# A change to a kernel

A Trainium2 kernel in raw Bass. Each change is traced through the code before it is run; then its result is given, and at the end why.

## The inputs

From the reference program:

~~~python
D_MODEL = 1024
BATCH = 1
SEQ = 512
DEPTH = 2
A_HEADS = 4
A_DK = 128
A_DV = 128
A_KD = A_HEADS * A_DK
A_WIDTH = A_HEADS * A_DV
A_CHUNK = 64
B_Q_HEADS = 8
B_KV_HEADS = 2
B_HEAD_DIM = 64
B_WIDTH = B_Q_HEADS * B_HEAD_DIM
B_KV_WIDTH = B_KV_HEADS * B_HEAD_DIM
WINDOW = 128
ROPE_DIM = B_HEAD_DIM // 4
ROPE_THETA = 500000.0
AB_IN_WIDTH = 2 * A_KD + 2 * A_WIDTH + B_WIDTH + 2 * B_KV_WIDTH
AB_OUT_WIDTH = A_WIDTH + B_WIDTH
POOL_WINDOWS = (2, 4, 8, 16)
POOL_GROUPS = 4
POOL_GROUP = D_MODEL // POOL_GROUPS
D_FF = 2816
CONV_WIDTH = 3
N_EVEN = (DEPTH + 1) // 2
N_ODD = DEPTH // 2
ALPHA = (2.0 * DEPTH) ** 0.25
BETA = (8.0 * DEPTH) ** -0.25
LN_EPS = 1e-5
RMS_EPS = 1e-6
F32 = jnp.float32
CTX_LEN = 256
GRID_W = 64
N_EVEN_2 = (DEPTH + 1) // 2
N_ODD_2 = DEPTH // 2
N_MOD = 6
EPS = 1e-6
MIX_WIDTH = D_MODEL
FOURIER_WIDTH = MIX_WIDTH // 2
FOURIER_GROUPS = 4
FOURIER_GROUP_DIM = FOURIER_WIDTH // FOURIER_GROUPS
GLA_HEADS = 4
GLA_DV = GLA_VAL_WIDTH // GLA_HEADS
def setup_inputs(seed=0):
    out = dict(first_inputs(seed))
    for name, value in second_inputs(seed + 1).items():
        if name != "x":
            out[name + "_2"] = value
    return out
def setup_inputs(seed=0):
    import zlib
    import numpy as np
    out = dict(_drawn_inputs(seed))
    spreads = {}
    factors = {'hgrn_norm_g': 8.0,
     'attn_sinks': 8.0,
     'pool_scale': 8.0,
     'ffn_conv_b': 8.0,
     'g_norm_mix_2': 3.739,
     'g_norm_ffn_2': 3.175,
     'g_norm_final_2': 2.723,
     'g_gla_out_2': 7.183,
     'g_q_2': 8.0,
     'g_k_2': 8.0,
     'b_ffn_conv_2': 3.739}
    for name, (base, spread) in spreads.items():
        noise = np.random.default_rng([zlib.crc32(name.encode()), seed]).standard_normal(out[name].shape)
        drawn = base * np.exp(spread * noise) if base else spread * noise
        out[name] = __import__('jax').numpy.asarray(drawn.astype(out[name].dtype))
    for name, factor in factors.items():
        out[name] = (out[name] * factor).astype(out[name].dtype)
    return out
~~~

## The kernel

This version passes the check below. Parts that the changes do not touch are left out, as marked.

~~~python
from contextlib import ExitStack
import itertools
import numpy as np
import concourse.bass as bass
from concourse import mybir
F32 = mybir.dt.float32
F32R = mybir.dt.float32r
I32 = mybir.dt.int32
U8 = mybir.dt.uint8
ALU = mybir.AluOpType
ACT = mybir.ActivationFunctionType
AX = mybir.AxisListType
# ... lines 13 to 38 left out
PORTIONS = ((0, 8), (8, 16), (16, 22))
# ... lines 40 to 50 left out
def _order():
# ... lines 52 to 66 left out
    for n, (first, end) in enumerate(PORTIONS):
        run(("up", 1, 0, n), "up10", 2 * first, 2 * (end - first))
        run(("down", 1, 0, n), f"down10_{n}", 0, KD, end - first)
# ... lines 70 to 97 left out
def bank_release(g):
    before = g - 4 if in_four(g) else buffer_before(g)
    return () if before is None or before < 0 else (RELEASE[before],)
# ... lines 101 to 118 left out
    def seen(self, name, key=None):
        return self.sem(name), self.table[name, key] if self.table else 1
# ... lines 121 to 133 left out
        self.tick, self.seen, self.made = signals.tick, signals.seen, signals.made
# ... lines 135 to 340 left out
def dve_add(k, g, f, tokens, gates):
    dve = k.nc.vector
    dve.wait_ge(*k.seen("product", g))
    for t0, tn, bank in segments(tokens):
        x = k.x[:, f, t0:t0 + tn]
        last = dve.scalar_tensor_tensor(x, k.ps[:, product_bank(g, bank), 0:tn], gates[bank], x, ALU.mult, ALU.add)
# ... lines 347 to 356 left out
def _spread(jobs, weights):
    slots, total, done, n, before = [], sum(weights), 0, 0, 0
    work = sum(len(j.vectors) for j in jobs)
    for w in weights:
        before += w
        first = n
        while n < len(jobs) and done + len(jobs[n].vectors) <= work * before / total + 1e-9:
            done += len(jobs[n].vectors)
# ... lines 365 to 389 left out
def dve_job(k, jobs, n):
# ... lines 391 to 395 left out
    if len(job.vectors) == 2:
        if n >= 2:
            dve.wait_ge(*k.seen("mods", jobs[n - 2].key))
        dve.tensor_tensor_reduce(k.m_term[n % 2][:, :], w, k.c_act[:, 1, :], 1.0, bias, ALU.mult, ALU.add, column(1)
# ... lines 400 to 404 left out
    dve.tensor_tensor_reduce(w, w, vector, 1.0, bias, ALU.mult, ALU.add, column(last)).then_inc(*k.tick("mods", job.key))
# ... lines 406 to 470 left out
def dve_shift(k, f):
    dve = k.nc.vector
    dve.wait_ge(*k.seen("shift_summed", f))
    dve.tensor_tensor(k.mod(0, 0, 0, f), shift_sum(k, f), k.col("ada_b", f), ALU.add).then_inc(*k.tick("mods", START[2 * f + 1].key))
def dve_start(k):
    dve = k.nc.vector
    dve.wait_ge(*k.seen("small", "first"))
    for name in ("ada_b", "mod_b"):
        scales = k.col(name, 0, 2 * NMOD).rearrange("p (l m f) -> p l m f", l=2, m=6)[:, :, 1::3, :]
        last = dve.tensor_scalar(scales, scales, 1.0, None, ALU.add)
# ... lines 481 to 648 left out
def dve_table(k, i):
# ... lines 650 to 657 left out
    dve.tensor_scalar(turns, ang, float(1.0 / TWO_PI), quarter, ALU.mult, ALU.add).then_inc(*step(0))
    dve.wait_ge(*k.seen("table_dve", (i, 0)))
    dve.tensor_scalar(turns, turns, 12582912.0, -12582912.0, ALU.add, ALU.add).then_inc(*step(1))
    src = ang
    for n, part in enumerate((6.28125, 0.0019350051879882812, 3.0199159819e-07)):
        dve.wait_ge(*k.seen("table_dve", (i, 1 + n)))
        dve.scalar_tensor_tensor(dst, turns, -part, src, ALU.mult, ALU.add).then_inc(*step(2 + n))
        src = dst
    dve.wait_ge(*k.seen("table_dve", (i, 4)))
    dve.tensor_scalar(dst, dst, quarter * TWO_PI, 3.1415925, ALU.add, ALU.min).then_inc(*step(5))
# ... lines 668 to 736 left out
def pe_scores(k, label, i, lhs, rhs, units, steps, some=(0, 1, 2)):
    pe, wide, groups = k.nc.tensor, is_wide(steps, i), score_groups(steps, i, len(units))
    before = i - 1 if i else None
    for g, (first, second, n) in enumerate(groups):
# ... lines 741 to 744 left out
        elif before is not None and is_wide(steps, before) and wide:
            pe.wait_ge(*k.seen("att", (label, before, g if g + 2 >= len(groups) else g + 2)))
        elif before is not None:
            pe.wait_ge(*k.seen("att", (label, before, len(score_groups(steps, before, len(units))) - 1 if wide or is_wide(steps, before) else g)))
# ... lines 749 to 913 left out
def dve_hg_gates(k, step):
# ... lines 915 to 921 left out
    elif step == 1:
# ... lines 923 to 929 left out
        dve.tensor_scalar(one_less, raw, -1.0, 1.0, ALU.mult, ALU.add).then_inc(*k.tick("hg_lb", 4))
    else:
# ... lines 932 to 935 left out
        for h in range(4):
            at = slice(h * LAT, (h + 1) * LAT)
            dve.tensor_scalar(kk[:, at], kk[:, at], one_less[:, h:h + 1], None, ALU.mult)
            last = dve.tensor_scalar(f[:, at], f[:, at], one_less[:, h:h + 1], raw[:, h:h + 1], ALU.mult, ALU.add)
        last.then_inc(*k.tick("hg_k"))
def dve_hg_logs(k):
# ... lines 942 to 945 left out
    for h in range(4):
        at = slice(h * LAT, (h + 1) * LAT)
        last = dve.tensor_tensor_scan(b[:, at], k.mean[:, :], f[:, at], 0.0, ALU.mult, ALU.add)
# ... lines 949 to 977 left out
def dve_hg_states(k):
# ... lines 979 to 982 left out
    for c in range(1, NC - 1):
        dve.wait_ge(*k.seen("state_add", ("h", c)))
        dve.wait_ge(*k.seen("state", ("h", c)))
        for h in range(H):
            last = dve.scalar_tensor_tensor(state[:, h, c + 1, :], state[:, h, c, :], k.mean[:, h * NC + c:h * NC + c + 1],
                                            k.ps[:, state_bank(c), h * P:(h + 1) * P], ALU.mult, ALU.add)
# ... lines 989 to 1016 left out
def dve_wa_rope(k, j):
# ... lines 1018 to 1025 left out
    dve.tensor_tensor(x, x, k.turned1, ALU.add).then_inc(*k.tick("roped", (j, "sum")))
# ... lines 1027 to 1154 left out
def dve_wa_maxima(k, n):
# ... lines 1156 to 1160 left out
    for heads, banks in pieces:
        got = k.ps[:, banks, :].rearrange("p b (i k) -> p (b i) k", k=nk)
        last = dve.scalar_tensor_tensor(sn[:, heads, :], got, 64 ** -0.5, mask.to_broadcast([P, heads.stop - heads.start, nk]), ALU.mult, ALU.add)
# ... lines 1164 to 1171 left out
def dve_wa_probs(k, n):
# ... lines 1173 to 1175 left out
    dve.tensor_tensor(rs, rs, es, ALU.add).then_inc(*k.tick("wa_dve", (n, 4)))
# ... lines 1177 to 1201 left out
def dve_sum_x(k, st, f):
# ... lines 1203 to 1208 left out
    dve.tensor_tensor(total, st_value(k, st, 0)[0] if f == 1 else total, x, ALU.add).then_inc(*k.tick("sum_x", (st, f)))
def dve_sum_squares(k, st, f):
# ... lines 1211 to 1216 left out
    dve.tensor_tensor(squares, st_value(k, st, 0)[1] if f == 1 else squares, q, ALU.add).then_inc(*k.tick("summing", (st, f)))
# ... lines 1218 to 1286 left out
def dve_residual(k, base, tokens, gates, st, slots=None, x_ready=None, ahead=0):
    for n in range(KD + 1):
        if n == 1 and x_ready:
            k.nc.vector.wait_ge(*k.seen(*x_ready))
        if n:
            dve_add(k, base + n - 1, n - 1, tokens, gates(n - 1))
# ... lines 1293 to 1308 left out
def act_norm(k, which, split=None):
# ... lines 1310 to 1339 left out
def dve_coefficients1(k, layer, m, which, mods):
# ... lines 1341 to 1352 left out
    dve.tensor_tensor(b, b, shift, ALU.add).then_inc(*k.tick("coef", (which, 1)))
def dve_norm(k, which, split=None):
# ... lines 1355 to 1451 left out
def dve_ffn(k, block, layer, tokens, gates, x_ready, st, coefficients, aside=None):
    for half in range(2):
# ... lines 1454 to 1465 left out
        if half:
            coefficients()
            dve_residual(k, base, tokens, gates, st, slots)
        for n in range(0 if half else KD):
# ... lines 1470 to 1474 left out
            if n:
                dve_add(k, base + n - 1, n - 1, tokens, gates(n - 1))
            for j in slots[n] if slots else ():
                dve_job(k, FFN_JOBS, j)
        if not half:
            dve_add(k, base + KD - 1, KD - 1, tokens, gates(KD - 1))
def dve_up(k, block, layer, half, tokens, n):
    dve, f, g, j, part = k.nc.vector, k.ffns[block, layer], BASE["up", block, layer, half] + n, n // 2, n % 2
    skip, key = TALL - tokens, (block, layer, half, j)
    if part == 0 or block == 1:
        taps, _ = ffn_taps(k, block, layer, half, j, part)
        dve.wait_ge(*k.seen("centre", g))
        for i, (d, w) in enumerate(taps[1:]):
            if i:
                dve.wait_ge(*k.seen("tap", g))
            for t0, tn, bank in segments(tokens):
                lo, hi = max(d, 0), tn + min(d, 0)
                o = f["conv"][part][:, t0 - skip + lo:t0 - skip + hi]
                last = dve.scalar_tensor_tensor(o, k.ps[:, product_bank(g, bank), lo - d:hi - d], w, o, ALU.mult, ALU.add)
# ... lines 1494 to 1515 left out
def pool_scaled(k):
    pool = k.nc.gpsimd
    for f in range(KD):
        x = k.x[:, f, LATS]
        pool.wait_ge(*k.seen("modulated", (("ln", 1), f)))
        pool.tensor_scalar(x, x, k.coef[:, 2, 1, f:f + 1], k.coef[:, 3, 1, f:f + 1], ALU.mult, ALU.add).then_inc(*k.tick("pool_scaled", f))
# ... lines 1522 to 1541 left out
    last.then_inc(*k.tick("product", tile))
# ... lines 1543 to 1640 left out
def dve_pool_add(k, f):
# ... lines 1642 to 1644 left out
    dve.scalar_tensor_tensor(x, k.ps[:, pooled_bank(f), :], k.pgate[:, f:f + 1], x, ALU.mult, ALU.add).then_inc(*k.tick(*pool_added(f)))
# ... lines 1646 to 1737 left out
def dve_coefficients2(k, i, layer, m, which, segs=(0, 1)):
# ... lines 1739 to 1767 left out
def dve_rms_low(k, i, tokens, f, banks):
# ... lines 1769 to 1772 left out
    for t0, tn, bank in segments(tokens):
        if bank in banks:
            ts = slice(t0, t0 + tn)
            dve.wait_ge(*k.seen("h_hi", rms_part(i, f, bank)))
            dve.scalar_tensor_tensor(k.h_lo[:, f, ts], u[:, ts], k.coef[:, 1, bank, f:f + 1], k.h_hi[:, f, ts].bitcast(F32), ALU.add, ALU.subtract
# ... lines 1778 to 1804 left out
def dve_context(k, n):
    dve, total = k.nc.vector, k.sum1[:, 1, CONTEXT]
    if n == 2 or 4 <= n < 2 + KD:
# ... lines 1808 to 1811 left out
        dve.tensor_tensor(total, k.tmp[0][:, CONTEXT] if f == 1 else total, k.tmp[f % 2][:, CONTEXT], ALU.add).then_inc(*k.tick("context_sum", f))
# ... lines 1813 to 1931 left out
def dve_fo_fold(k, g):
# ... lines 1933 to 1938 left out
    for n, (t0, tn, _) in enumerate(FOLDED):
# ... lines 1940 to 1942 left out
        last = dve.scalar_tensor_tensor(left, left, 2.0, u[:, t0 + tn - 1:t0 + half:-1], ALU.mult, ALU.add)
# ... lines 1944 to 2098 left out
def dve_gl_gates(k, d):
# ... lines 2100 to 2106 left out
    for f in range(2):
        at = slice(f * TALL, (f + 1) * TALL)
        last = dve.tensor_tensor_scan(e[:, at], k.rstd[:, :], loga[:, at], 0.0, ALU.mult, ALU.add)
# ... lines 2110 to 2113 left out
    else:
        dve.tensor_tensor(e, e, loga, ALU.subtract).then_inc(*k.tick("gl_back", 0))
        dve.wait_ge(*k.seen("gl_back", 0))
        dve.tensor_tensor(k.gends[:, 1, :].unsqueeze(2), n3(e)[:, :, CHUNK - 1:CHUNK], n3(loga)[:, :, CHUNK - 1:CHUNK], ALU.add
# ... lines 2118 to 2183 left out
def pe_gl_states(k, h0):
    pe, (e0, e1), state = k.nc.tensor, gl_views(k)[2], gl_views(k)[4]
# ... lines 2186 to 2191 left out
    for h, c, d in adds:
        rows = slice((h % 2) * 64, (h % 2) * 64 + 64)
        last = pe.matmul(gl_mixed(k, h)[:, c * P:(c + 1) * P], state[rows, d, f * NC2 + c, :],
                         (e0, e1)[d][rows, f * TALL + c * CHUNK:f * TALL + (c + 1) * CHUNK], start=False, stop=(h, c, d) in ends.values())
# ... lines 2196 to 2216 left out
def act_gl_decays(k):
    act, (e0, e1), s16, steps = k.nc.scalar, gl_views(k)[2], 1.0 / 16.0, len(GL_STEPS)
# ... lines 2219 to 2221 left out
    act.activation(gl_decayed_keys(k, 1), e1, ACT.Exp, scale=s16).then_inc(*k.tick("kd_decay", ("g", 1)))
# ... lines 2223 to 2226 left out
    act.activation(e1, e1, ACT.Exp, scale=s16).then_inc(*k.tick("q_decay", ("g", 1)))
# ... lines 2228 to 2266 left out
def dve_gl_first(k):
    dve, (_, kk, (e0, e1), doubled, _) = k.nc.vector, gl_views(k)
# ... lines 2269 to 2274 left out
def dve_gl_args(k, level):
    dve, (e0, e1), half = k.nc.vector, gl_views(k)[2], 1 << level
    keys, queries, b0, b1 = (runs(a, 2 * half) for a in (*gl_pair(k, level), e0, e1))
    left, right = slice(0, half), slice(half, 2 * half)
    mid0, mid1 = (part(b, slice(m, m + 1)).to_broadcast([*keys.shape[:-1], half]) for b, m in ((b0, half - 1), (b1, half)))
    dve.tensor_tensor(part(keys, left), mid0, part(b0, left), ALU.subtract)
    dve.tensor_tensor(part(queries, right), part(b0, right), mid0, ALU.subtract)
    dve.tensor_tensor(part(keys, right), part(b1, right), mid1, ALU.subtract)
    dve.tensor_tensor(part(queries, left), mid1, part(b1, left), ALU.subtract).then_inc(*k.tick("decay_arg", ("g", level)))
def dve_gl_level(k, i, copies_first):
    dve = k.nc.vector
    if i == 0:
        dve.wait_ge(*k.seen("zeroed", "g"))
    if copies_first:
        dve_scores(k, "g", i, k.gatt, k.gmasks, 24, GL_STEPS, (0, 1))
    if i < len(GL_STEPS):
        dve_gl_decayed(k, i)
    if not copies_first:
        dve_scores(k, "g", i, k.gatt, k.gmasks, 24, GL_STEPS, (0, 1))
def dve_gl_decayed(k, level):
    dve, (q, kk, _, _, _) = k.nc.vector, gl_views(k)
    keys, queries = gl_pair(k, level)
    dve.wait_ge(*k.seen("decay", ("g", level)))
    dve.tensor_tensor(keys, keys, kk, ALU.mult)
    dve.tensor_tensor(queries, queries, q, ALU.mult).then_inc(*k.tick("decayed", ("g", level)))
def dve_gl_rest(k, i):
    dve_scores(k, "g", i, k.gatt, k.gmasks, 24, GL_STEPS, (2,))
    if i + 1 < len(GL_STEPS):
        dve_gl_args(k, i + 1)
def dve_gl_decays(k):
    dve, (q, kk, (e0, e1), _, _), steps = k.nc.vector, gl_views(k), len(GL_STEPS)
    v3 = lambda a: a.rearrange("p (n c) -> p n c", c=CHUNK)
    wide = lambda a: a.unsqueeze(2).to_broadcast([P, 2 * NC2, CHUNK])
    kd0, kd1 = (gl_decayed_keys(k, d) for d in range(2))
    dve.wait_ge(*k.seen("kd_decay", ("g", 1)))
    dve.tensor_tensor(kd1, kd1, kk, ALU.mult).then_inc(*k.tick("kd", ("g", 1)))
    dve.tensor_tensor(v3(kd0), wide(k.gends[:, 0, :]), v3(e0), ALU.subtract).then_inc(*k.tick("kd_arg", "g"))
    dve.tensor_tensor(v3(e1), wide(k.gends[:, 1, :]), v3(e1), ALU.subtract).then_inc(*k.tick("q_arg"))
    dve.wait_ge(*k.seen("kd_decay", ("g", 0)))
    dve.tensor_tensor(kd0, kd0, kk, ALU.mult).then_inc(*k.tick("kd", ("g", 0)))
    dve.wait_ge(*k.seen("q_decay", ("g", 0)))
    dve.tensor_tensor(e0, e0, q, ALU.mult)
    dve.wait_ge(*k.seen("q_decay", ("g", 1)))
    dve.tensor_tensor(e1, e1, q, ALU.mult).then_inc(*k.tick("q_decayed", "g"))
def dve_gla(k):
    dve = k.nc.vector
    dve.wait_ge(*k.seen("q_decayed", "g"))
    dve.wait_ge(*k.seen("end_decay", "g"))
    dve_gl_states(k, 1)
    dve_fo_low(k, 0)
    dve_fo_low(k, 1)
    dve_gl_states(k, 0)
    dve_fo_low(k, 2)
    dve_fo_low(k, 3)
    dve_split(k, BASE["out2"] + 1)
    for h in range(4):
        o = gl_head(k, h)
        dve.wait_ge(*k.seen("root", ("g", h)))
        dve.scalar_tensor_tensor(o, o, k.col("ggla", h), gl_roots(k), ALU.mult, ALU.mult).then_inc(*k.tick("normed", ("g", h)))
        dve.wait_ge(*k.seen("normed", ("g", h)))
        dve.wait_ge(*k.seen("gl_silu", min(h, 1)))
        dve.tensor_tensor(o, o, k.silu(h), ALU.mult).then_inc(*k.tick("value", ("gla", 4 + h)))
        if h:
            dve_low(k, "gla", 4 + h - 1, slice(0, TALL), gl_head(k, h - 1))
    dve_low(k, "gla", 7, slice(0, TALL), gl_head(k, 3))
def dve_gl_states(k, d):
    dve, state = k.nc.vector, gl_views(k)[4]
    for n in range(NC2 - 1):
        c, nxt, (bank, half) = GL_ORDER[d][n], GL_ORDER[d][n + 1], gl_add_place(d, n)
        dve.wait_ge(*k.seen("state_add", ("g", d, min(n | 1, NC2 - 2))))
        if n:
            dve.wait_ge(*k.seen("state", ("g", d, n)))
        for f in range(2):
            new, add = state[:, d, f * NC2 + nxt, :], k.ps[:, bank, half * 256 + f * P:half * 256 + (f + 1) * P]
            if n:
                at = f * NC2 + c
                last = dve.scalar_tensor_tensor(new, state[:, d, at, :], k.gexp[:, d, at:at + 1], add, ALU.mult, ALU.add)
            else:
                last = dve.tensor_copy(new, add)
        last.then_inc(*k.tick("state", ("g", d, n + 1)))
EARLY, LATE = slice(0, HALF_T), slice(HALF_T, TALL)
# ... lines 2356 to 2362 stand in the diff
    return end - first
def product_of(q):
    p, m = divmod(q, len(PRODUCTS))
    return p, {2: 3, 3: 2}.get(m, m) if p == 0 else m
def fold_product(n, q):
    down = BASE["down", 1, 0, n]
    return ("product", {STEPS - 3: down + KD - 2, STEPS - 1: down + KD - 1}.get(q, ("fold", n, q)))
def slot_free(n, q):
    down = BASE["down", 1, 0, n]
    before = [i for i in range(q) if SLOT_OF[i] == SLOT_OF[q]]
    if before:
        return fold_product(n, before[-1])
    return "product", down - 2 if SLOT_OF[q] < 3 else down - 1
def fold_bank(p, role):
    return {"A": (4, 0), "E": (5, 1), "B": (6, 7)}[role][p % 2]
def row_tile(k, n, p, row):
    g = BASE["down", 1, 0, n] + 2 * p + row
    if row and p % 2:
        return k.w_other, "loaded1", g
    return k.w_raw[g % 2], f"w_load{g % 2}", g
def quad(k, n, p, name):
    row, column, width = int(name[1]) - 1, int(name[2]) - 1, count_of(n) // 2 * P
    return row_tile(k, n, p, row)[0][:, column * width:(column + 1) * width]
def row_loaded(k, n, p, row):
    _, name, g = row_tile(k, n, p, row)
    return k.seen(name, g)
def added(n, p, what):
    down = BASE["down", 1, 0, n]
    return ("taken", {"e2": down + 2 * p, "a4": down + 2 * p + 1}.get(what, ("fold", n, p, what)))
ADDED = ("a1", "e1", "a2", "b", "a3", "e2", "a4")
def sp_row(k, n, p, row):
    sp, down = k.nc.sync, BASE["down", 1, 0, n]
    tile, name, g = row_tile(k, n, p, row)
    if row == 0 and p == 0:
        sp.wait_ge(*k.seen("w_lo", down - 2))
    elif row == 0:
        sp.wait_ge(*k.seen("folded", ("S4", n, p - 1)))
        sp.wait_ge(*k.seen("w_lo", ("fold", n, 7 * (p - 1) + (3 if p > 1 else 2))))
    elif p == 0:
        sp.wait_ge(*k.seen("w_lo", down - 1))
    elif p == 1:
        sp.wait_ge(*k.seen("gated", down - 1))
    else:
        sp.wait_ge(*k.seen("w_lo", ("fold", n, 7 * (p - 2) + 6)))
    kt = count_of(n)
    sp.dma_start(tile[:, 0:kt * P], k.ins[f"down10_{n}"][2 * p + row, :, :]).then_inc(*k.tick(name, g, 16))
def sp_after_fold(k, n, i):
    g = BASE["down", 1, 0, n] + KD + i
    sp, (name, tile, kt) = k.nc.sync, ORDER[g]
    if i == 0:
        sp.wait_ge(*k.seen("folded", ("S4", n, 3)))
        sp.wait_ge(*k.seen("w_lo", ("fold", n, 24)))
    else:
        sp.wait_ge(*k.seen("w_lo", ("fold", n, 20)))
    sp.dma_start(k.w_raw[g % 2][:, 0:kt * P], k.ins[name][tile, :, :]).then_inc(*k.tick(f"w_load{g % 2}", g, 16))
def sp_fold(k):
    for n in range(len(PORTIONS)):
        up = BASE["up", 1, 0, n]
        for t in range(2 if n else 3, 2 * count_of(n)):
            sp_fetch(k, up + t)
        for p, row in ((0, 0), (0, 1), (1, 1), (1, 0), (2, 1), (2, 0), (3, 1), (3, 0)):
            sp_row(k, n, p, row)
        for i in range(2):
            sp_after_fold(k, n, i)
    sp_fetch(k, QKV + 2)
def pe_fold_product(k, n, q, part=None, first=True, last=True):
    pe, pairs, (p, m) = k.nc.tensor, count_of(n) // 2, product_of(q)
    _, operand, role = PRODUCTS[m]
    down = BASE["down", 1, 0, n]
    if first:
        pe.wait_ge(*k.seen("w_lo", ("fold", n, q)))
        if m == 0 and p >= 2:
            pe.wait_ge(*k.seen(*added(n, p - 2, "a4")))
        if m == 0 and p == 1:
            pe.wait_ge(*k.seen("taken", down - 1))
        if m in (2, 4, 5, 6):
            pe.wait_ge(*k.seen(*added(n, p, {2: "a1", 4: "a2", 5: "e1", 6: "a3"}[m])))
    o = OPERANDS.index(operand)
    wh, wl = k.slot_hi[SLOT_OF[q]], k.slot_lo[SLOT_OF[q]]
    for i in range(pairs) if part is None else part:
        if p == 0 and i == pairs - 1:
            pe.wait_ge(*k.seen("g_lo", (1, 0, PORTIONS[n][1] - 1 - (operand in ("B11", "T1")), operand if operand[0] == "T" else "B")))
        th, tl = k.comb_hi[i][:, o, :], k.comb_lo[i][:, o, :]
        ah, al = wh[:, i * P:(i + 1) * P], wl[:, i * P:(i + 1) * P]
        for turn, (a, b) in enumerate(((ah, th), (ah, tl), (al, th))):
            op = pe.matmul(k.ps[:, fold_bank(p, role), 0:HALF_T], a, b, start=m in (0, 1, 3) and i == 0 and turn == 0,
                           stop=i == pairs - 1 and turn == 2, skip_group_check=True)
    if last:
        op.then_inc(*k.tick(*fold_product(n, q)))
def pe_fold(k):
    for n in range(len(PORTIONS)):
        up, pairs = BASE["up", 1, 0, n], count_of(n) // 2
        if n == 0:
            pe_pair(k, up, TALL, k.h_hi, k.h_lo, rms_parts(1), apart=True)
        for t in range(0 if n else 2, 2 * count_of(n)):
            pe_product(k, up + t, TALL, k.h_hi, k.h_lo)
        early, late = range(pairs - 1), range(pairs - 1, pairs)
        pe_fold_product(k, n, 0)
        pe_fold_product(k, n, 1)
        pe_fold_product(k, n, 2, early, last=False)
        pe_fold_product(k, n, 3, early, last=False)
        pe_fold_product(k, n, 3, late, first=False)
        pe_fold_product(k, n, 2, late, first=False)
        for q in range(4, STEPS):
            pe_fold_product(k, n, q)
    pe_sums(k, ("rms", 2))
def act_weights_high(k, n, q):
    act, (p, m), slot, width = k.nc.scalar, product_of(q), SLOT_OF[q], count_of(n) // 2 * P
    name = PRODUCTS[m][0]
    if name[0] == "A":
        act.wait_ge(*row_loaded(k, n, p, int(name[1]) - 1))
        value = quad(k, n, p, name)
    else:
        act.wait_ge(*k.seen("folded", (name, n, p)))
        value = k.second_sum[:, 0:width] if name == "S2" else k.slot_sum[slot][:, 0:width]
    if name[0] == "A" or name == "S2":
        act.wait_ge(*k.seen(*slot_free(n, q)))
    act.activation(k.slot_hi[slot][:, 0:width], value, ACT.Copy).then_inc(*k.tick("w_hi", ("fold", n, q)))
def dve_weights_sum(k, n, p, name):
    dve, width, down = k.nc.vector, count_of(n) // 2 * P, BASE["down", 1, 0, n]
    m = {"S1": 1, "S2": 2, "S3": 4, "S4": 5}[name]
    q = 7 * p + ({2: 3}.get(m, m) if p == 0 else m)
    lo = k.slot_sum[SLOT_OF[q]][:, 0:width]
    a11, a12, a21, a22 = (quad(k, n, p, a) for a in ("A11", "A12", "A21", "A22"))
    second = k.second_sum[:, 0:width]
# ... lines 2488 to 2499 stand in the diff
    elif name == "S3":
        op = dve.tensor_tensor(lo, a11, a21, ALU.subtract)
    else:
        dve.wait_ge(*k.seen("folded", ("S2", n, p)))
        op = dve.tensor_tensor(lo, a12, second, ALU.subtract)
    op.then_inc(*k.tick("folded", (name, n, p)))
def dve_weights_low(k, n, q):
    dve, (p, m), slot, width = k.nc.vector, product_of(q), SLOT_OF[q], count_of(n) // 2 * P
    name, low = PRODUCTS[m][0], k.slot_lo[SLOT_OF[q]][:, 0:width]
    value = quad(k, n, p, name) if name[0] == "A" else k.second_sum[:, 0:width] if name == "S2" else k.slot_sum[slot][:, 0:width]
    dve.wait_ge(*k.seen("w_hi", ("fold", n, q)))
    dve.tensor_tensor(low, value, k.slot_hi[slot][:, 0:width].bitcast(F32), ALU.subtract).then_inc(*k.tick("w_lo", ("fold", n, q)))
def dve_partial(k, n, q, gates):
    dve, (p, m) = k.nc.vector, product_of(q)
    tile = 2 * p + (m in (1, 4, 6))
# ... lines 2515 to 2520 stand in the diff
    op.then_inc(*k.tick(*added(n, p, ADDED[m])))
def act_up10(k, n, t):
    act, g, part, last = k.nc.scalar, BASE["up", 1, 0, n] + t, t % 2, PORTIONS[n][0]
    j = last + t // 2
    taps, bias = ffn_taps(k, 1, 0, 0, j, part)
    act.wait_ge(*k.seen("product", g))
    if t >= 2:
        act.wait_ge(*k.seen("gated", g - 1 - part))
    elif n:
        act.wait_ge(*k.seen("w_lo", ("fold", n - 1, STEPS - 1)))
    for t0, tn, bank in segments(TALL):
        op = act.activation(k.conv10[part][:, t0:t0 + tn], k.ps[:, product_bank(g, bank), 0:tn], ACT.Identity, scale=taps[0][1], bias=bias)
    op.then_inc(*k.tick("centre", g))
    if part == 0:
        u = k.conv10[0][:, :]
        act.wait_ge(*k.seen("taken", g))
        act.activation(u, u, ACT.Silu).then_inc(*k.tick("silu", g))
def gated_key(n, j):
    return "gated", BASE["up", 1, 0, n] + 2 * (j - PORTIONS[n][0]) + 1
def comb(k, n, j, first, last):
    i = (j - PORTIONS[n][0]) // 2
    flat = lambda c: c[i][:, first:last + 1, :].rearrange("p o t -> p (o t)")
    return flat(k.comb_hi), flat(k.comb_lo)
def g_value(k, j, what):
    return {"B": k.g10[1][:, :] if j % 2 else k.g10[0][:, EARLY], "T1": k.turn1[:, :], "T2": k.turn1[:, :],
            "T3": k.g10[0][:, LATE], "T4": k.turn4[:, :]}[what]
def g_place(k, n, j, what):
    if what == "B":
        return comb(k, n, j, 2, 3) if j % 2 else comb(k, n, j, 0, 0)
    o = OPERANDS.index(what)
    return comb(k, n, j, o, o)
def act_g_high(k, n, j, what):
    act = k.nc.scalar
    act.wait_ge(*(k.seen(*gated_key(n, j)) if what == "B" else k.seen("folded", (what, n, j))))
    if n and j == PORTIONS[n][0] and what == "B":
        act.wait_ge(*k.seen(*fold_product(n - 1, STEPS - 1)))
    act.activation(g_place(k, n, j, what)[0], g_value(k, j, what), ACT.Copy).then_inc(*k.tick("g_hi", (1, 0, j, what)))
def dve_g_low(k, n, j, what):
    dve = k.nc.vector
    high, low = g_place(k, n, j, what)
    dve.wait_ge(*k.seen("g_hi", (1, 0, j, what)))
    dve.tensor_tensor(low, g_value(k, j, what), high.bitcast(F32), ALU.subtract).then_inc(*k.tick("g_lo", (1, 0, j, what)))
def dve_turned(k, n, j, what):
    dve, even, odd, turn1, turn4 = k.nc.vector, k.g10[0], k.g10[1], k.turn1[:, :], k.turn4[:, :]
    dve.wait_ge(*(k.seen("folded", ("T2", n, j)) if what == "T4" else k.seen(*gated_key(n, j))))
    if what == "T1":
        op = dve.tensor_tensor(turn1, even[:, LATE], even[:, EARLY], ALU.subtract)
    elif what == "T2":
        op = dve.tensor_tensor(turn1, odd[:, LATE], turn1, ALU.subtract)
    elif what == "T3":
        op = dve.tensor_tensor(even[:, LATE], odd[:, LATE], even[:, LATE], ALU.subtract)
    else:
        op = dve.tensor_tensor(turn4, odd[:, EARLY], turn1, ALU.subtract)
    op.then_inc(*k.tick("folded", (what, n, j)))
def dve_taps10(k, n, t):
    dve, g, part = k.nc.vector, BASE["up", 1, 0, n] + t, t % 2
    taps, _ = ffn_taps(k, 1, 0, 0, PORTIONS[n][0] + t // 2, part)
    dve.wait_ge(*k.seen("centre", g))
    for i, (d, w) in enumerate(taps[1:]):
        if i:
            dve.wait_ge(*k.seen("tap", g))
        for t0, tn, bank in segments(TALL):
            lo, hi = max(d, 0), tn + min(d, 0)
            o = k.conv10[part][:, t0 + lo:t0 + hi]
            op = dve.scalar_tensor_tensor(o, k.ps[:, product_bank(g, bank), lo - d:hi - d], w, o, ALU.mult, ALU.add)
        op.then_inc(*k.tick("taken" if i else "tap", g))
def dve_gated10(k, n, j):
    dve, g = k.nc.vector, gated_key(n, j)[1]
    dve.wait_ge(*k.seen("silu", g - 1))
    dve.wait_ge(*k.seen("taken", g))
    dve.tensor_tensor(k.g10[j % 2][:, :], k.conv10[0][:, :], k.conv10[1][:, :], ALU.mult).then_inc(*k.tick("gated", g))
def g_parts(j):
    return ("B", "T2", "T3", "T4") if j % 2 else ("B", "T1")
def act_fold(k):
    for n in range(len(PORTIONS)):
        up, tiles10, end, rms = BASE["up", 1, 0, n], 2 * count_of(n), PORTIONS[n][1], n == len(PORTIONS) - 1
        for t in range(tiles10):
            if t == tiles10 - 1:
                for q in range(3):
                    act_weights_high(k, n, q)
            elif n or t:
                act_split(k, up + t + 1)
            if t:
                act_up10(k, n, t - 1)
            if t and t % 2 == 0:
                for what in g_parts(PORTIONS[n][0] + t // 2 - 1):
# ... lines 2607 to 2617 stand in the diff
        act_split(k, BASE["down", 1, 0, n] + KD)
    down = BASE["down", 1, 0, len(PORTIONS) - 1]
    act_square(k, ("rms", 2), KD - 2, down)
    act_square(k, ("rms", 2), KD - 1, down)
    act_split(k, QKV + 1)
def dve_fold(k):
    gates = gates2(k, 0, 5)
    for n in range(len(PORTIONS)):
        up, tiles10, end, rms = BASE["up", 1, 0, n], 2 * count_of(n), PORTIONS[n][1], n == len(PORTIONS) - 1
        for t in range(tiles10):
            if t == tiles10 - 1:
                dve_weights_sum(k, n, 0, "S1")
                for q in range(3):
                    dve_weights_low(k, n, q)
            elif n or t:
                dve_split(k, up + t + 1)
            if t:
                dve_taps10(k, n, t - 1)
            if t and t % 2 == 0:
                dve_g(k, n, PORTIONS[n][0] + t // 2 - 1)
        dve_weights_sum(k, n, 0, "S3")
        dve_weights_sum(k, n, 0, "S2")
        dve_taps10(k, n, tiles10 - 1)
        dve_gated10(k, n, end - 1)
        dve_partial(k, n, 0, gates)
        dve_weights_low(k, n, 3)
# ... lines 2644 to 2675 stand in the diff
def dve_g(k, n, j):
    dve_gated10(k, n, j)
    for what in g_parts(j)[1:]:
        dve_turned(k, n, j, what)
    for what in g_parts(j):
        dve_g_low(k, n, j, what)
def pe_out2(k):
    ready = [("h_lo", ("fourier", c)) for c in range(4)] + [("h_lo", ("gla", c)) for c in range(4, KD)]
    pe_residual(k, BASE["out2"], TALL, k.h_hi, k.h_lo, ready, ("rms", 1), paired=True)
NS, HEADS = TALL // P, 8
HALF, HALF_P = TALL // 2, P // 2
QKV = BASE["qkv"]
PERIODS = HEADS + 2
PARTS = [range(0, 3), range(3, 5), range(0), range(5, 8)]
QUERY_BANK, SUM_BANK = 3, 1
def steps_of(p):
    return [4 * (p - 2) + t for t in range(NT)] if p >= 2 else []
def sp_attention(k):
    sp = k.nc.sync
    sp.wait_ge(*k.seen("taken", QKV - 1))
    sp.dma_start(k.acos[:, :], k.ins["cos2"]).then_inc(*k.tick("load", "cos2", 16))
    sp.dma_start(k.asin[:, :], k.ins["sin2"]).then_inc(*k.tick("load", "sin2", 16))
    for i in range(12):
        sp_fetch(k, QKV + i + 3)
        if i == 1:
            for j in range(2):
                sp_swap_key(k, j)
        if 4 <= i:
            sp_swap_query(k, i - 4)
    sp_tiles(k, BASE["attout"], KD)
def sp_swap_key(k, j):
    sp = k.nc.sync
    sp.wait_ge(*k.seen("kept", QKV + j))
    for half in range(2):
        to, of = (slice(HALF_P * h, HALF_P * (h + 1)) for h in (half, 1 - half))
        sp.dma_start(k.k_turn[to, j, :], k.k_raw[of, j, LATS]).then_inc(*k.tick("swap", ("key", j, half), 16))
def sp_swap_query(k, p):
    sp = k.nc.sync
    sp.wait_ge(*k.seen("kept", QKV + 4 + p))
    sp.wait_ge(*k.seen("roped", ("q", p - 1, "sum") if p else ("k", 1, "sum")))
    for half in range(2):
        to, of = (slice(HALF_P * h, HALF_P * (h + 1)) for h in (half, 1 - half))
        sp.dma_start(k.aturn[to, :], k.q_raw[p % 2][of, :]).then_inc(*k.tick("swap", (p, half), 16))
def pe_attention(k):
    pe = k.nc.tensor
    pe_pair(k, QKV, TALL, k.h_hi, k.h_lo, rms_parts(2), apart=True)
    pe_product(k, QKV + 2, TALL, k.h_hi, k.h_lo)
    pe_key_sums(k, 0)
    pe_product(k, QKV + 3, TALL, k.h_hi, k.h_lo)
    pe_key_sums(k, 1)
    pe_values(k, 0)
    pe_query(k, 0, range(KD))
    pe_values(k, 1)
    pe_query_sum(k, 0)
    pe_query(k, 1, range(KD))
    for p in range(2, PERIODS):
        for t, s in enumerate(steps_of(p)):
            if p < HEADS and t != 1:
                pe_query(k, p, PARTS[t])
            if p >= HEADS and t != 2:
                c = 3 * (p - HEADS) + min(t, 2)
                pe_attout_part(k, 0, range(c, c + 1))
            pe_score(k, s)
            if t == 2 and p >= 3:
                pe_mix(k, p - 3)
            if s >= 2:
                pe_probs(k, s - 2)
            if t == 0 and p <= HEADS:
                pe_query_sum(k, p - 1)
            if t == 1 and p < HEADS:
                pe_query(k, p, PARTS[t])
    pe_attout_part(k, 1, range(3))
    pe_probs(k, 4 * HEADS - 2)
    pe_attout_part(k, 1, range(3, 4))
    pe_probs(k, 4 * HEADS - 1)
    pe_attout_part(k, 1, range(4, 5))
    pe_mix(k, HEADS - 1)
    pe_attout_part(k, 1, range(5, 6))
    for c in (6, 7):
        for n in range(2):
# ... lines 2756 to 3036 left out
def dve_rope(k, key, x, other, gain):
# ... lines 3038 to 3044 left out
    dve.tensor_tensor(x, x, other, ALU.add).then_inc(*k.tick("roped", (*key, "sum")))
# ... lines 3046 to 3203 left out
def build(nc, ins, out, table):
    with ExitStack() as ctx:
        k = Kernel(nc, ctx, ins, out, table)
        k.turns = set()
# ... lines 3208 to 3267 left out
def layout(inputs):
# ... lines 3269 to 3297 left out
    for name, up, down in (("0", g["ffn_w_up"], g["ffn_w_down"]), ("1", g["w_ffn_up_2"], g["w_ffn_down_2"])):
        for layer in range(2):
            t = tiles(up[layer])
            a[f"up{name}{layer}"] = t.reshape(2, FT, P, D).transpose(1, 0, 2, 3).reshape(2 * FT, P, D)
            if name == "1" and layer == 0:
                for n, (first, end) in enumerate(PORTIONS):
                    rows = down[0].reshape(FT, P, D)
                    rows = np.concatenate([rows[first:end:2], rows[first + 1:end:2]])
                    a[f"down10_{n}"] = tiles(rows.reshape((end - first) * P, D))
# ... lines 3307 to 3329 left out
~~~

## The check

Each version is built for the chip and then run in the instruction-level simulator with its race detector on. The run must end, and the outputs must be finite and agree with the reference within bounds. A version can fail by a data race, a semaphore race, a deadlock, NaN or inf, wrong values, a read of memory that it has not written, or a refusal by the build. The simulator fills memory that was never written with NaN and refuses most reads of bytes that still belong to an earlier tile. The race detector takes semaphore waits and drains, with what follows from them, as order. Queue order serves between TensorE's matmuls and transposes, except in the row-tile case below; on another engine it does not order a compute instruction's write after an earlier compute instruction's read, whatever the distance. It also counts as data races, when nothing orders them, two engines on one PSUM bank and 32-partition quadrant, reads included; two matmuls from different row tiles of one tiling mode into one bank and quadrant; and two Pool instructions in which different Q7 cores both read or both write the same 16 partitions, the cores being counted from each operand's start partition. A wait on an engine's compute instruction covers its earlier compute instructions. Most reads of SBUF or PSUM bytes last written under another tensor's name are refused, padding included.

## Change 1, to the kernel above

~~~diff
--- before.py
+++ after.py
@@ -2356,7 +2356,7 @@
 PRODUCTS = (("A11", "B11", "A"), ("S1", "T1", "E"), ("S2", "T2", "A"), ("A12", "B21", "B"), ("S3", "T3", "A"), ("S4", "B22", "E"), ("A22", "T4", "A"))
 OPERANDS = ("B11", "T1", "B21", "B22", "T2", "T3", "T4")
 STEPS = len(PRODUCTS) * KD // 2
-SLOT_OF = [0, 1, 2, 3, 4] * 5 + [0, 3, 4]
+SLOT_OF = [0, 1, 2, 3, 4] * 4 + [0, 1, 3, 4, 2, 0, 3, 4]
 LEAD = 4
 def count_of(n):
     first, end = PORTIONS[n]
@@ -2488,12 +2488,12 @@
     if name != "S2":
         dve.wait_ge(*k.seen(*slot_free(n, q)))
     if name == "S1":
-        for row in range(2):
-            dve.wait_ge(*row_loaded(k, n, p, row))
+        dve.wait_ge(*row_loaded(k, n, p, 1))
         op = dve.tensor_tensor(lo, a21, a22, ALU.add)
     elif name == "S2":
         dve.wait_ge(*k.seen("folded", ("S1" if p else "S3", n, p)))
         if p:
+            dve.wait_ge(*row_loaded(k, n, p, 0))
             op = dve.tensor_tensor(second, k.slot_sum[SLOT_OF[7 * p + 1]][:, 0:width], a11, ALU.subtract)
         else:
             op = dve.tensor_tensor(second, a22, k.slot_sum[SLOT_OF[4]][:, 0:width], ALU.subtract)
@@ -2515,6 +2515,8 @@
     tokens = ((0, CTX, 0), (CTX, HALF_T, 1)) if m in (0, 3, 6) else ((HALF_T, TALL, 1),)
     base = 0 if m in (0, 3, 6) else HALF_T
     dve.wait_ge(*k.seen(*fold_product(n, q)))
+    if m in (3, 4, 5):
+        dve.wait_ge(*k.seen(*added(n, p, {3: "a1", 4: "e1", 5: "a2"}[m])))
     for t0, t1, seg in tokens:
         x = k.x[:, tile, t0:t1]
         op = dve.scalar_tensor_tensor(x, k.ps[:, fold_bank(p, PRODUCTS[m][2]), t0 - base:t1 - base], gates(tile)[seg], x, ALU.mult, ALU.add)
@@ -2607,11 +2609,15 @@
                     act_g_high(k, n, PORTIONS[n][0] + t // 2 - 1, what)
         act_up10(k, n, tiles10 - 1)
         act_weights_high(k, n, 3)
-        for what in g_parts(end - 1):
+        for what in ("B", "T2"):
+            act_g_high(k, n, end - 1, what)
+        act_weights_high(k, n, 4)
+        act_weights_high(k, n, 5)
+        for what in ("T3", "T4"):
             act_g_high(k, n, end - 1, what)
         if rms:
             act_tables(k)
-        for q in range(4, STEPS):
+        for q in range(6, STEPS):
             act_weights_high(k, n, q)
             if rms and q >= 10 and q % 7 in (3, 4):
                 act_square(k, ("rms", 2), 2 * (q // 7) - 2 + (q % 7 == 4), BASE["down", 1, 0, n])
@@ -2644,32 +2650,47 @@
         dve_turned(k, n, end - 1, "T2")
         dve_g_low(k, n, end - 1, "B")
         dve_g_low(k, n, end - 1, "T2")
+        dve_weights_sum(k, n, 0, "S4")
         dve_turned(k, n, end - 1, "T3")
-        dve_turned(k, n, end - 1, "T4")
+        dve_partial(k, n, 3, gates)
         dve_weights_low(k, n, 4)
         dve_g_low(k, n, end - 1, "T3")
-        dve_partial(k, n, 3, gates)
         dve_partial(k, n, 1, gates)
+        dve_turned(k, n, end - 1, "T4")
+        dve_weights_low(k, n, 5)
+        dve_partial(k, n, 4, gates)
         dve_g_low(k, n, end - 1, "T4")
+        dve_weights_low(k, n, 6)
+        dve_partial(k, n, 2, gates)
+        dve_weights_sum(k, n, 1, "S1")
+        dve_weights_low(k, n, 7)
+        dve_weights_sum(k, n, 1, "S2")
+        dve_partial(k, n, 5, gates)
+        dve_weights_low(k, n, 8)
         if rms:
             dve_coefficients2(k, 2, 1, 0, "gmix")
-        dve_weights_sum(k, n, 0, "S4")
-        for q in range(5, STEPS + LEAD):
-            before = q - LEAD
-            if before not in (1, 3):
-                dve_partial(k, n, before, gates)
+        done = set(range(6))
+        for q in range(9, STEPS + LEAD):
+            for before in range(q - LEAD + 1):
+                if before not in done:
+                    dve_partial(k, n, before, gates)
+                    done.add(before)
             p, m = divmod(q + 1, 7)
-            if q + 1 < STEPS and PRODUCTS[m][0] in ("S1", "S3", "S4") and q + 1 > 5:
+            sum_next = q + 1 < STEPS and PRODUCTS[m][0] in ("S1", "S3", "S4")
+            near = sum_next and SLOT_OF[q + 1] in SLOT_OF[q - 3:q]
+            if sum_next and not near:
                 dve_weights_sum(k, n, p, PRODUCTS[m][0])
             if q < STEPS:
-                if q % 7 == 0:
-                    dve_weights_low(k, n, q)
-                    dve_weights_sum(k, n, p, "S2")
-                else:
-                    dve_weights_low(k, n, q)
-            if rms and q >= 11 and q % 7 in (4, 5):
+                dve_weights_low(k, n, q)
+            if near:
+                dve_partial(k, n, q - LEAD + 1, gates)
+                done.add(q - LEAD + 1)
+                dve_weights_sum(k, n, p, PRODUCTS[m][0])
+            if q % 7 == 0 and q < STEPS:
+                dve_weights_sum(k, n, p, "S2")
+            if rms and 11 <= q < STEPS and q % 7 in (4, 5):
                 dve_sum_squares(k, ("rms", 2), 2 * (q // 7) - 2 + (q % 7 == 5))
-            if q == STEPS:
+            if q == STEPS + 1:
                 dve_split(k, BASE["down", 1, 0, n] + KD)
         if rms:
             dve_sum_squares(k, ("rms", 2), KD - 2)
~~~

### Trace

1. Hunks in order.
 - `SLOT_OF`: old `[0..4]*5 + [0,3,4]`; new `[0..4]*4 + [0,1,3,4,2,0,3,4]`. Both have 28 entries, equal to STEPS = 7*8//2. q=22..24 change from 2,3,4 to 3,4,2.
 - `dve_weights_sum`: S1 waits for row 1 only; S2 (p≥1) waits for row 0.
 - `dve_partial`: m=3, 4, 5 wait on the `taken` ticks a1, e1, a2.
 - `act_fold`: w_hi of q=4, 5 moves between the T2 and T3 copies.
 - `dve_fold`: the order of sums, lows and partials changes.

2. Slots by q: 0-4 → 0-4; 5-9 → 0-4; 10-14; 15-19; q=20:0, 21:1, 22:3, 23:4, 24:2, 25:0, 26:3, 27:4. In `slot_free`, slots below 3 wait on `down - 2` and others on `down - 1` when no earlier user exists; later users wait on the previous user's product. q=24 (slot 2) waits on q=17, q=22 (slot 3) on q=18, q=26 (slot 3) on q=22, q=27 (slot 4) on q=23. All of these come from the list itself.

3. Does S1 lose a needed wait? It reads a21 and a22, both in row 1 (`row = int(name[1]) - 1`). For p=0 the row 0 wait disappears, but S2 there reads a22 and slot_sum only, and S3 reads a11 after `dve_weights_low(0)`, which waits for `w_hi` of q=0, itself after ACT's `row_loaded(...,0)`. That chain orders the load before DVE's read. For p≥1, S2 waits for row 0 before a11, and S3 and S4 follow on the same queue after that wait.

4. Row 0 of p≥1 is loaded after `folded S4 (p-1)` and `w_lo 7*(p-1)+(3 if p>1 else 2)`. For p=1 that is w_lo 2 and S4 of p=0. A12 at p=0 is product m=3, at step q=2 since `{2: 3, 3: 2}`, so w_lo 2 is its last use. S4 reads a12 and comes before. Row 1 for p=1 goes to `w_other`; p=2 row 1 waits w_lo 6 (A22 of p=0, m=6). S2 at p=0 reads a22 and S1 a21, earlier on DVE. Sound.

5. Semaphore order on DVE for p=0, n: S1, low 0,1,2, taps, S3, S2, taps, gated, partial 0, low 3, `T2`, low B, then T2's low, S4, T3, partial 3, low 4, low T3, partial 1, T4, low 5, partial 4, low T4, low 6, partial 2, S1(p=1), low 7, S2(p=1), partial 5, low 8. Here partial takes q and product_of swaps: q=2 is m=3, q=3 is m=2. So `dve_partial(3)` is A (a2), and `dve_partial(2)` is b (m=3).

6. Each partial's bank: q=0 m=0 bank A 4; q=1 m=1 bank E 5; q=3 m=2 A; q=2 m=3 B 6; q=4 m=4 A; q=5 m=5 E; q=6 m=6 A. PE waits: m=2 on a1, m=4 on a2, m=5 on e1, m=6 on a3. DVE gives a1, a2, e1, a3 (q=4), b, e2 (q=5), a4. New DVE waits: m=3 on a1, issued earlier; m=4 on e1, since `dve_partial(1)` precedes partial 4; m=5 on a2. All are ticked earlier on DVE, so none stalls for ever.
 The x regions: tile 2p, base 0 for m=0 and m=3, so b reads what a1 wrote; a2 (m=2, tile 2p, late half) and e2 (m=5) share the second; e1 (m=1, tile 2p+1, late) and a3 (m=4). The new waits cover exactly these pairs. m=6 (tile 2p+1, early) is alone.

7. Is there a cycle at p=0? PE order: q0, q1, q2 early, q3 early, q3 late, q2 late, q4... The q3 product needs a1 first, and w_lo 3: DVE partial 0 and low 3. PE q0 needs, on its last pair, `g_lo B` of end-2 for B11 (an early half), so it finishes without the last g. q1 needs T1 of end-2. q2 late needs B21, i.e. g_lo B of end-1; q3 late needs T2 of end-1. DVE supplies both before S4.
 S4: `slot_free(5)` is slot 0's earlier user q=0, product 0, finished. It waits `folded S2`, done. Then T3 waits on gated only. Then partial 3 waits for product 3, which needs w_lo 3, B not needed, T2 low: supplied. 

8. Low 4 waits on w_hi 4: ACT issues B, T2, w_hi 4, w_hi 5, T3, T4. w_hi 4 waits `folded S3`, done early; w_hi 5 waits `folded S4`, before T3 on DVE, so neither blocks. S3's slot 4 is free at `product down-1`, unaltered. ACT then copies T3 after `folded T3`. Low T3 follows low 4 on DVE: fine. Partial 1 needs product 1, done. T4 waits `folded T2`, then writes turn4 from turn1 and odd. T2's low has already read turn1. Low 5 has w_hi 5. Partial 4 needs product 4: w_lo 4, a2, T3; supplied. What is q=4's operand? m=4 uses T3; m=5 uses B22; m=6 uses T4. Low T4 then low 6: ACT's w_hi 6 after T4 is q=6, slot 1, slot_free product 1. Partial 2 waits product 2, done.

9. S1(p=1), q=8, slot 3: slot_free(8) is product q=3, done. Row 1 of p=1 goes to w_other after `gated down-1`. Low 7: w_hi 7, slot 2, waits row 0 of p=1 and product 2, finished. Row 0 needs S4 and w_lo 2: done. SP order is (0,0),(0,1),(1,1),(1,0): fine. S2(p=1) reads slot_sum[3] (S1), before it is overwritten; second_sum was last read by S4 p=0 and w_lo 3. ACT also read second_sum for w_hi 3, observed through low 3. DVE's own read by low 3 and S4 needs an order before S2's write: `folded S1 (p=1)` is waited, and a wait on an engine's compute instruction covers its earlier compute instructions. Closed. Partial 5: product 5 needs w_lo 5, e1. Low 8: w_hi 8 slot 3.

10. The loop from q=9: done={0..5}. q=9: before up to 5, nothing; q+1=10, m=3: no sum; low 9 (S2, slot 4, product 4). q=10: partial 6; q+1=11 is S3, slot 1, SLOT_OF[7:10]=2,3,4, not near; slot_free product 6, sum, low 10. q=11: partial 7; S4 q=12, slot 2, slots 8-10 are 3,4,0; sum waits product 7. Low 11. q=12: partial 8, low 12 (q+1=13 A22). q=13: partial 9; q+1=14 none; low 13. q=14: partial 10; S1 q=15, slot 0, SLOT_OF[11:14]=1,2,3; free product 10. Low 14, S2(p=2).
 Is partial order still legal with PE? m=2 in p=1 is q=9, needing a1 = partial 7, done at q=11; low 9 at q=9. PE's q=10 (b) follows q=9, then partial 9 at q=13 feeds q=11. Low 13 waits w_hi 13, slot 3, product 8: done. Nothing circular.

11. Tail: q=18: S4? 7*2+5=19, q+1=18 is S3 (slot 3) at q=17, slots 14-16 = 4,0,1, free product 13, partial 13 done at q=17. q=18: S4 q=19 slot 4, slots 15-17 = 0,1,2. q=21: partial 17; S1 q=22, slot 3, SLOT_OF[18:21]=3,4,0: near. So low 21, partial 18, then S1 with slot_free product 18, then S2(p=3). w_hi 21 is ACT's A11, slot 1, free q=16. Partial 18 waits product 18, needing a2 of p=2, q=16, done at q=20. Its m=4 wait on e1 (q=15) is past.
 S2(p=3) reads slot_sum[SLOT_OF[22]]=3, written by S1; row 0 of p=3 needs S4 p=2 and w_lo 17, done. q=22: partial 19, low 22; q=23: partial 19 done... q-4=19; low 23, slot 4, product 19. q=24: partial 20; S3 q=25, slot 0, slots 21-23 = 1,3,4: not near; free product 20. Low 24. q=25: S4 q=26, slot 3, SLOT_OF[22:25]=3,4,2: near. Partial 21, low 25, partial 22, sum waits product 22: it follows product 21 on PE, whose wait needs a4 of p=1, met.
 q=22 iteration: `before` reaches 18, already done; q=23 gives 19. So at q=22 nothing, as partial 19 is at 23.

12. second_sum between p=2 and p=3: S2(p=3) comes after low 16 and S4 q=19, and waits `folded S1`. For q=22 near, S1's slot_sum[3] was last read by low 18 and w_hi 18; product 18's wait follows w_lo 18. Row 1 for p=3 needs w_lo 13; p=2's uses w_raw. `sp_after_fold` i=1 waits w_lo 20: tile w_raw[0] held p=2 row 1, whose last user is q=20. i=0 waits S4 p=3 and w_lo 24, A12 (m=3, q=24). S3 reads a11, before S4.

13. PE banks for p≥2, m=0, wait a4 of p-2. For the E and B banks of p: m=1 in p=2 reuses bank 5, last read by partial 5 (q=5), which precedes partial 6 on DVE; a4 covers it. Bank B 6 by partial 2 at p=0 likewise. p=1 waits `taken down-1`. For p=3, m=0 at q=21 waits partial 13, issued at q=17 and before low 21. Closed.

14. `dve_split` at q==STEPS+1=29 writes the low part of weight tile `down+KD`; ACT issues `act_split` after its loop. Its w_lo tile slots may reuse the slots of the fold; the unprinted split code decides. With slots 0..2 last used at q=25 (0), 21 (1), 24 (2), and fold products' names `down+KD-2` at q=25 and `down+KD-1` at q=27, a generic wait on product `g-2` would cover q=25 and, by PE order, q=24. This is consistent with moving slot 2's last use to 24, not later. DVE partials in the loop reach q-4=27 at q=31, so all 28 are done.
 RMS: at q=11..27 with q%7 in (4,5): q=11, 12 give tiles 0, 1; q=25, 26 give 4, 5; ACT's squares sit at q≥10, q%7 in (3,4): q=10, 11, 17, 18, 24, 25. The old guard had q up to 31 with q%7=4,5 only below 28 too (32, 33 absent), so the guard changes nothing.

15. Do ACT's squares block? `act_square(k, ..., 0)` after w_hi 10 needs tile 0's last partial (e2, q=5) and tile 1's after w_hi 11 (a4, q=6). DVE issues partial 5 before low 8 and partial 6 at q=10 before low 10; no wait on later ACT work. For q=17 ACT squares tile 2, needing partial 12: DVE at q=16, before low 17. q=18: tile 3, a4 is partial 13 at q=17. q=24: tile 4 needs partial 19 at q=23; q=25: tile 5 needs partial 20 at q=24. `dve_sum_squares` 1 at q=12 follows ACT's square at 11. `dve_coefficients2` moves slightly later than low 8 and its waits are unprinted.

16. Forecast: no access found unordered and no cycle found. The riskiest new access is S1 of p=3 into slot 3 two steps after S3's product, closed by `dve.wait_ge(*k.seen(*slot_free(n, q)))` with partial 18 placed ahead of it. The remaining doubt lies in the unprinted split and coefficient code. The version should pass.

Verdict before the run: it passes the check (chance of passing: 77 in 100).

### Result

The version passed the check. It also gave the right result on a Trainium2 chip.

## Why change 1 passed

A near version failed with a data race:

~~~text
RaceCondition: Single-core race (core 0)
READ(x_49) without proper synchronization with prior op WRITE(x_49) which is DVE instruction #1637, but this READ is only synchronized with DVE instructions through #1636.
[cut]
~~~

From that version to this one:

~~~diff
--- before.py
+++ after.py
@@ -2516,4 +2516,6 @@
     base = 0 if m in (0, 3, 6) else HALF_T
     dve.wait_ge(*k.seen(*fold_product(n, q)))
+    if m in (3, 4, 5):
+        dve.wait_ge(*k.seen(*added(n, p, {3: "a1", 4: "e1", 5: "a2"}[m])))
     for t0, t1, seg in tokens:
         x = k.x[:, tile, t0:t1]
~~~

The weakest place is the second update of one `x` half at p=0. `dve_partial` for q=4 (m=4, a3) reads and rewrites tile 1, late tokens, which q=1 (m=1, e1) wrote. The change issues q=3 (a2), low 4, low `T3`, q=1, `T4`, low 5, q=4.

Product 4 on PE waits for `w_lo` 4, a2 and `g_lo` of `T3`, all earlier on DVE than e1. Low 5 waits for `w_hi` 5, which waits for `S4`; the change moves `S4` ahead of e1 too. So without the added wait nothing makes DVE observe e1. In the passing kernel before the change, `S4` came after e1, so low 5's wait covered it before q=4.

The message fits: the write would be e1's single instruction, #1637, and #1636 the low `T3` just before it (likely; the message names no pair). The line `{3: "a1", 4: "e1", 5: "a2"}` supplies e1. At p≥1 the order is e1, a2, so product 4's a2 wait already covers it; by the printed waits m=3 and m=5 are covered through PE as well.

Rule, from the check and the Vector engine page: queue order does not make a same-engine read-after-write safe; a semaphore wait does. What the near version gives on a chip is not run.

The trace in hindsight. Step 6 decided it: it pairs a3 with e1 and finds the new waits match the pairs. It does not show that m=4 at p=0 is the pair that needs one, and step 16 names another place as riskiest.

Step 4, "w_lo 2 is its last use": `S4` reads a12 after low 2; the load is safe because it waits on `S4` too. Step 11, "q=22: partial 19": that trip issues none, and 19 comes at q=23, as the step later corrects. Step 16, "two steps after S3's product": slot 3's uses are q=18 and q=22, four apart, with the sum formed in trip 21.

Step 14 guessed at the left-out split code, and step 15 left the coefficient waits open; the pass settles both for the simulator.

To carry over. When same-engine read-modify-writes of one buffer are reordered, check for each pair that some wait before the later one covers the earlier write, and whether a moved producer such as `S4` used to supply that cover.
